# A change to a kernel

A Trainium2 kernel in Tile for eight cores. Each change is traced through the code before it is run; then its result is given, and at the end why.

## The inputs

From the reference program:

~~~python
D_MODEL = 1024
BATCH = 1
SEQ = 512
DEPTH = 1
GRID_W = 64
N_MEM = 256
EPS = 1e-6
ATT_HEADS = 8
ATT_KV_HEADS = 2
ATT_HEAD_DIM = 64
ATT_WIDTH = ATT_HEADS * ATT_HEAD_DIM
KV_WIDTH = ATT_KV_HEADS * ATT_HEAD_DIM
ROPE_THETA = 10000.0
Q_BLOCK = 128
SGU_GROUPS = 4
SGU_WIDTH = 512
SGU_GROUP_CH = SGU_WIDTH // SGU_GROUPS
SGU_CHUNK = 128
IN_COLS = ATT_WIDTH + 2 * KV_WIDTH + 2 * SGU_WIDTH + 2 * D_MODEL
X_HEADS = 4
X_HEAD_DIM = 128
X_WIDTH = X_HEADS * X_HEAD_DIM
N_GROUPS = 4
EXPERTS_PER_GROUP = 4
N_EXPERTS = N_GROUPS * EXPERTS_PER_GROUP
TOP_K = 2
D_EXPERT = 512
kernel_name = "hybrid_gated_gqa_gmlp_hmoe_encoder"
_drawn_inputs = setup_float32
def setup_float32(seed: int = 0) -> dict:
    key = jax.random.key(0)
    ks = iter(jax.random.split(key, 40))
    L = DEPTH
    f32 = jnp.float32
    def nrm(shape, scale):
        return jax.random.normal(next(ks), shape, f32) * scale
    def gain(shape):
        return 1.0 + 0.1 * jax.random.normal(next(ks), shape, f32)
    return {
        'x': nrm((BATCH, SEQ, D_MODEL), 1.0),
        'mem': nrm((BATCH, N_MEM, D_MODEL), 1.0),
        'g_mix': gain((L, D_MODEL)),
        'w_in': nrm((L, D_MODEL, IN_COLS), D_MODEL ** -0.5),
        'g_q': gain((L, ATT_HEAD_DIM)),
        'g_k': gain((L, ATT_HEAD_DIM)),
        'w_att_out': nrm((L, ATT_WIDTH, D_MODEL), ATT_WIDTH ** -0.5),
        'sgu_ln_g': gain((L, SGU_WIDTH)),
        'sgu_ln_b': nrm((L, SGU_WIDTH), 0.02),
        'w_s': nrm((L, SGU_GROUPS, SGU_CHUNK, SGU_CHUNK), 0.5 * SGU_CHUNK ** -0.5),
        'b_s': 1.0 + nrm((L, SGU_GROUPS, SGU_CHUNK), 0.1),
        'w_sgu_out': nrm((L, SGU_WIDTH, D_MODEL), SGU_WIDTH ** -0.5),
        'w_out': nrm((L, D_MODEL, D_MODEL), D_MODEL ** -0.5),
        'g_cross': gain((L, D_MODEL)),
        'g_mem': gain((L, D_MODEL)),
        'w_cq': nrm((L, D_MODEL, X_WIDTH), D_MODEL ** -0.5),
        'w_ckv': nrm((L, D_MODEL, 2 * X_WIDTH), D_MODEL ** -0.5),
        'w_co': nrm((L, X_WIDTH, D_MODEL), X_WIDTH ** -0.5),
        'g_moe': gain((L, D_MODEL)),
        'w_rg': nrm((L, D_MODEL, N_GROUPS), D_MODEL ** -0.5),
        'b_rg': nrm((L, N_GROUPS), 0.01),
        'w_re': nrm((L, D_MODEL, N_EXPERTS), D_MODEL ** -0.5),
        'b_re': nrm((L, N_EXPERTS), 0.01),
        'w_gate': nrm((L, N_EXPERTS, D_MODEL, D_EXPERT), D_MODEL ** -0.5),
        'w_up': nrm((L, N_EXPERTS, D_MODEL, D_EXPERT), D_MODEL ** -0.5),
        'w_down': nrm((L, N_EXPERTS, D_EXPERT, D_MODEL), D_EXPERT ** -0.5),
        'g_final': gain((D_MODEL,)),
    }
def setup_float32(seed=0):
    import zlib
    import numpy as np
    out = dict(_drawn_inputs(seed))
    spreads = {}
    factors = {'g_q': 7.466,
     'g_k': 7.169,
     'sgu_ln_b': 6.183,
     'g_cross': 4.043,
     'b_rg': 20.104,
     'b_re': 12.583}
    for name, (base, spread) in spreads.items():
        noise = np.random.default_rng([zlib.crc32(name.encode()), seed]).standard_normal(out[name].shape)
        drawn = base * np.exp(spread * noise) if base else spread * noise
        out[name] = __import__('jax').numpy.asarray(drawn.astype(out[name].dtype))
    for name, factor in factors.items():
        out[name] = (out[name] * factor).astype(out[name].dtype)
    return out
def setup_inputs():
    return {k: jnp.asarray(v).astype(jnp.bfloat16) for k, v in setup_float32(0).items()}
~~~

## The kernel

This version passes the check below. Parts that the changes do not touch are left out, as marked.

~~~python
import contextlib
import numpy as np
import concourse.bass as bass
from concourse import mybir
AF = mybir.ActivationFunctionType
OP = mybir.AluOpType
AX = mybir.AxisListType
BF = mybir.dt.bfloat16
F32 = mybir.dt.float32
FR = mybir.dt.float32r
G8 = [list(range(8))]
C8 = ("core_a", "core_b", "hbm")
EPS = 1e-6
CAP = 128
def input_shard_spec():
    return {
        "w_ckv": (None, None, C8),
        "sgu_ln_g": (None, C8),
        "sgu_ln_b": (None, C8),
        "w_s": (None, ("core_a", "core_b"), None, None),
        "b_s": (None, ("core_a", "core_b"), None),
        "w_gate": (None, C8, None, None),
        "w_up": (None, C8, None, None),
        "w_down": (None, C8, None, None),
    }
def _rope_tables():
    pos = np.arange(512)
    row = (pos // 64).astype(np.float32)
    col = (pos % 64).astype(np.float32)
    inv = (10000.0 ** (-np.arange(16, dtype=np.float32) / 16)).astype(np.float32)
    ang = np.concatenate([row[:, None] * inv, col[:, None] * inv], axis=1)
    t = np.stack([np.cos(ang) * 8.0, np.sin(ang) * 8.0], axis=1).astype(np.float32)
    return np.ascontiguousarray(t.reshape(4, 128, 2, 32).transpose(1, 0, 2, 3))
def kernel(tc, ins, outs):
    nc = tc.nc
    V, A, P, T, SP = nc.vector, nc.scalar, nc.gpsimd, nc.tensor, nc.sync
    with contextlib.ExitStack() as es:
        sb = es.enter_context(tc.sbuf_pool(name="sb", bufs=1))
        dbl = es.enter_context(tc.sbuf_pool(name="dbl", bufs=2))
        pp = es.enter_context(tc.psum_pool(name="pp", bufs=5))
        pr = es.enter_context(tc.psum_pool(name="pr", bufs=1))
        E_ = mybir.EngineType
# ... lines 43 to 45 left out
        def load(out, src, after=None, depth=3):
            d = SP.dma_start(out=out, in_=src)
            if len(flow) >= depth:
                tc.add_manual_dep(d.ins, flow[-depth].ins.name, sync_dep, reason="paced loads")
            if after is not None:
                tc.add_manual_dep(d.ins, after.ins.name, sync_dep, reason="exchange goes first")
            flow.append(d)
            return d
        nosync = mybir.DependencyInfo(mybir.DependencyClass.NoSync, mybir.DependencyReason.DATA)
        last_pool = []
        def po(inst):
            if last_pool:
                tc.add_manual_dep(inst.ins, last_pool[-1].ins.name, nosync, reason="GpSimd order")
            last_pool.append(inst)
            return inst
        def warm(n):
            for _ in range(n):
                mm(wbank[:], ident[:], wz[:], True, True)
        def S(name, shape, dt=BF, tag=None):
            return sb.tile(list(shape), dt, name=name, tag=tag or name)
        def D(name, shape, dt=F32, tag=None):
            return dbl.tile(list(shape), dt, name=name, tag=tag or name.rstrip("0123456789"))
        def PS(name, shape, dt=F32):
            return pp.tile(list(shape), dt, name=name, tag="ps")
        def coll(dst, src, st, **kw):
            with tc.collective(replica_groups=G8, shared_outs=[dst], sems=1, stream=st) as cc:
                (recv,) = cc.sems
                n = cc.remote_dma_broadcast_einops(dst, src, remote_sem=recv, **kw)
                po(cc.last_trigger)
                cc.wait_inc(recv, n, acquire=[dst])
        def mm(out, l, r, start, stop):
            T.matmul(out, l, r, start=start, stop=stop, skip_group_check=True)
        def rsq(ap, p, n):
            po(P.tensor_tensor(ap, ap, nhalf[0:p, 0:n], OP.pow))
        def ptr3(ap, n):
            return ap.unsqueeze(2).to_broadcast([128, ap.shape[1], n])
        wbank = pr.tile([128, 512], F32, name="wbank", tag="wbank")
        ident = S("ident", [128, 128])
        P.memset(ident[:], 1.0)
        P.affine_select(out=ident[:], in_=ident[:], compare_op=OP.is_equal, fill=0.0, base=0, pattern=[[-1, 128]], channel_multiplier=1)
        gm8 = S("gm8", [8, 128])
        A.dma_start(out=gm8[:], in_=ins["g_mix"][0].rearrange("(k p) -> k p", p=128))
        x = ins["x"][0]
        xt = [S(f"xt{i}", [128, 1024]) for i in range(4)]
        for i in range(4):
            SP.dma_start(out=xt[i][:], in_=x[i * 128:(i + 1) * 128, :])
        pid = SP.partition_id()
        wv = ins["w_in"][0].rearrange("(k p) c -> p k c", p=128)
        wA = S("wA", [128, 5, 8, 64])
        offs = [pid * 64, pid // 4 * 64 + 512, pid * 64 + 1280, pid // 4 * 64 + 640, pid * 64 + 768]
        for n in range(5):
            SP.dma_start(out=wA[:, n], in_=wv[:, :, bass.ds(offs[n], 64)])
        wG = S("wG", [128, 8, 256])
        SP.dma_start(out=wG[:], in_=wv[:, :, bass.ds(pid * 256 + 1792, 256)])
        rope_d = nc.inline_tensor(_rope_tables(), name="rope_tab")
        rope = S("rope", [128, 4, 2, 32], F32)
        gqk = S("gqk", [128, 2, 64])
        A.dma_start(out=gqk[:, 0], in_=ins["g_q"][0:1, :].partition_broadcast(128))
        A.dma_start(out=gqk[:, 1], in_=ins["g_k"][0:1, :].partition_broadcast(128))
        A.dma_start(out=rope[:], in_=rope_d[:])
        nhalf = S("nhalf", [128, 8], F32)
# ... lines 107 to 113 left out
        wsr = S("wsr", [128, 128])
        SP.dma_start(out=wsr[:], in_=ins["w_s"][0, 0])
        bsc = S("bsc", [128, 1])
        SP.dma_start(out=bsc[:], in_=ins["b_s"][0].rearrange("o p -> p o"))
        gsw = S("gsw", [128, 2, 64])
        gv2 = gqk[:].rearrange("p a (j t) -> p a j t", t=2)
        gs2 = gsw[:].rearrange("p a (j t) -> p a j t", t=2)
        po(P.tensor_scalar(gs2[:, :, :, 0], gv2[:, :, :, 1], -1.0, None, OP.mult))
        po(P.tensor_copy(gs2[:, :, :, 1], gv2[:, :, :, 0]))
        TA = S("TA", [128, 4, 2, 64], F32)
        TB = S("TB", [128, 4, 2, 64], F32)
        for a in range(2):
            for n, (tab, gg) in enumerate(((TA, gqk), (TB, gsw))):
                for t in range(2):
                    po(P.tensor_tensor(tab[:, :, a].rearrange("p i (j t) -> p i j t", t=2)[:, :, :, t], rope[:, :, n],
                                       gg[:, a].rearrange("p (j t) -> p j t", t=2)[:, :, t].unsqueeze(1).to_broadcast([128, 4, 32]), OP.mult))
        gv = S("gv", [32, 128])
        for n, nm in enumerate(["g_cross", "g_moe", "g_mem"]):
            SP.dma_start(out=gv[n * 8:n * 8 + 8, :], in_=ins[nm][0].rearrange("(k p) -> k p", p=128))
        SP.dma_start(out=gv[24:32, :], in_=ins["g_final"].rearrange("(k p) -> k p", p=128))
        mt = [S(f"mt{i}", [128, 1024]) for i in range(2)]
        for i in range(2):
            load(mt[i][:], ins["mem"][0, i * 128:(i + 1) * 128, :])
        wckv = S("wckv", [128, 8, 128])
        load(wckv[:], ins["w_ckv"][0].rearrange("(k p) c -> p k c", p=128))
        wAS = S("wAS", [128, 8, 1024])
        for h in range(4):
            for nm, p0 in (("w_att_out", 0), ("w_sgu_out", 64)):
                load(wAS[p0:p0 + 64, 2 * h:2 * h + 2], ins[nm][0, 128 * h:128 * h + 128].rearrange("(k p) c -> p k c", p=64))
        xown = S("xown", [64, 1024])
        SP.dma_start(out=xown[:], in_=x[bass.ds(pid * 64, 64), :])
        wOut = S("wOut", [128, 8, 1024])
        def load_out(h, after=None):
            load(wOut[:, h:h + 1], ins["w_out"][0, 128 * h:128 * h + 128].rearrange("(k p) c -> p k c", p=128), after=after)
        for h in range(6):
            load_out(h)
        idr = S("idr", [128, 128], FR)
        V.tensor_copy(idr[:], ident[:])
        wz = S("wz", [128, 512])
        V.memset(wz[:], 0.0)
        onr = S("onr", [128, 128], FR)
        V.tensor_scalar(onr[:], ident[:], 0.0, 1.0, OP.mult, OP.add)
        ones = S("ones", [128, 128])
        V.memset(ones[:], 1.0)
        gps = PS("gps", [128, 8], BF)
        T.transpose(gps[:], gm8[:], ident[:8, :8])
        gmx = S("gmx", [128, 8], F32)
        V.tensor_copy(gmx[:], gps[:])
        xT = S("xT", [128, 8, 512], FR)
        ss = S("ss", [128, 4], F32)
        def sumsq(eng, i):
            jk = D(f"jk{i}", [128, 1024], BF, tag="jk")
            if eng is A:
                A.activation(jk[:], xt[i][:], AF.Square, accum_out=ss[:, i:i + 1])
            else:
                V.scalar_tensor_tensor(jk[:], xt[i][:], 1.0, xt[i][:], OP.mult, OP.mult, accum_out=ss[:, i:i + 1])
        wB = S("wB", [128, 8, 5, 64], FR)
        def conv(eng, n):
            return (eng.copy if eng is A else eng.tensor_copy)(wB[:, :, n], wA[:, n])
        for i in range(4):
            ps = PS(f"tx{i}", [128, 8, 128], BF)
            for k in range(8):
                T.transpose(ps[:, k], xt[i][:, k * 128:(k + 1) * 128], ident[:])
            V.tensor_tensor(xT[:, :, i * 128:(i + 1) * 128], ps[:], ptr3(gmx[:], 128), OP.mult)
        sumsq(A, 0)
        conv(A, 0)
        sumsq(A, 1)
        conv(A, 1)
        sumsq(A, 2)
        conv(A, 4)
        sumsq(A, 3)
        po(conv(P, 2))
        po(conv(P, 3))
        warm(5)
        mx_ = S("mx_", [128, 4], F32)
        V.tensor_scalar(mx_[:], ss[:], 1.0 / 1024, EPS, OP.mult, OP.add)
        e64 = S("e64", [128, 4], F32)
        V.tensor_scalar(e64[:], mx_[:], 64 * EPS, None, OP.mult)
        rsm = S("rsm", [128, 4], F32)
        po(P.tensor_tensor(rsm[:], mx_[:], nhalf[:, 0:4], OP.pow))
        wH = S("wH", [128, 8, 256], FR)
        rsh = S("rsh", [128, 4], F32)
        po(P.tensor_scalar(rsh[:], rsm[:], 0.5, None, OP.mult))
        po(P.tensor_copy(wH[:, 0:4], wG[:, 0:4]))
        gsv = S("gsv", [128, 4, 64], F32)
        gu = S("gu", [128, 4, 64])
        vb = S("vb", [128, 4, 64])
        st = S("st", [128, 4, 2], F32)
        ssq = S("ssq", [128, 4, 2], F32)
        qk = S("qk", [128, 4, 2, 64], FR)
        t1s = []
        def normed(i, a):
            V.tensor_tensor(qk[:, i, a], t1s[i][:, a], ssq[:, i, a:a + 1].to_broadcast([128, 64]), OP.mult)
        for i in range(4):
# ... lines 208 to 210 left out
            t1 = dbl.tile([128, 2, 64], F32, name=f"t1{i}", tag="t1", bufs=4)
# ... lines 212 to 218 left out
            for a in (1, 0):
                jq = D(f"js{i}{a}", [128, 64], BF, tag="jq")
                A.activation(jq[:], z[:, a * 64:a * 64 + 64], AF.Square, accum_out=ssq[:, i, a:a + 1])
            A.activation(gsv[:, i], z[:, 128:192], AF.Gelu_apprx_tanh, scale=rsm[:, i:i + 1], accum_out=st[:, i, 0:1])
            A.activation(gu[:, i], z[:, 256:320], AF.Gelu_apprx_tanh, scale=rsm[:, i:i + 1])
            A.activation(vb[:, i], z[:, 192:256], AF.Copy, scale=rsm[:, i:i + 1])
            V.tensor_tensor(t1[:], t1[:], t2[:], OP.add)
            t1s.append(t1)
            if i % 2 == 1:
                V.tensor_tensor(ssq[:, i - 1:i + 1], ssq[:, i - 1:i + 1], e64[:, i - 1:i + 1].unsqueeze(2).to_broadcast([128, 2, 2]), OP.add)
                rsq(ssq[:, i - 1:i + 1].rearrange("p a b -> p (a b)"), 128, 4)
                if i == 1:
                    po(P.tensor_copy(wH[:, 4:8], wG[:, 4:8]))
            if i == 2:
                for a in (1, 0):
                    normed(0, a)
                    normed(1, a)
        A.activation(dum[:], nhalf[:], AF.Exp)
        for i in range(4):
            jv = D(f"jv{i}", [128, 64], tag="jv")
            V.scalar_tensor_tensor(jv[:], gsv[:, i], 1.0, gsv[:, i], OP.mult, OP.mult, accum_out=st[:, i, 1:2])
        stR = S("stR", [128, 8, 8], F32)
        coll(stR[:], st[:].rearrange("p i a -> p (i a)"), "st", repeat="R p f -> S p R f")
        wsT = S("wsT", [128, 128])
        gps2 = PS("gps2", [128, 32], BF)
        gT = S("gT", [128, 32], F32)
        qT = S("qT", [64, 512], FR)
        kT = S("kT", [64, 512], FR)
        tq = pr.tile([128, 512], FR, name="tq", tag="res0")
        tk = pr.tile([128, 512], FR, name="tk", tag="res1")
        def turned(b, a, dst, ps, cp):
            sl = slice(b * 256, b * 256 + 256)
            for i in (2 * b, 2 * b + 1):
                T.transpose(ps[0:64, i * 128:(i + 1) * 128], qk[:, i, a], idr[:])
            cp(dst[:, sl], ps[0:64, sl])
        gth = [S(f"gth{b}", [128, 2, 256]) for b in range(2)]
        def gate_mm(i, z):
            for k in range(8):
                mm(z, xT[:, k, i * 128:(i + 1) * 128], wH[:, k], k == 0, k == 7)
        def gate_act(i, z):
            A.activation(gth[i // 2][:, i % 2], z, AF.Tanh, scale=rsh[:, i:i + 1])
        zg0 = PS("zg0", [128, 2, 256])
        gate_mm(0, zg0[:, 0])
        turned(0, 1, kT, tk, A.copy)
        turned(0, 0, qT, tq, V.tensor_copy)
        gate_mm(1, zg0[:, 1])
        gate_act(0, zg0[:, 0])
        gate_act(1, zg0[:, 1])
        T.transpose(gps2[:], gv[:], ident[:32, :32])
        V.tensor_copy(gT[:], gps2[:])
        def gcol(n):
            return gT[:, n * 8:(n + 1) * 8]
        wckg = S("wckg", [128, 8, 128])
        po(P.tensor_tensor(wckg[:], wckv[:], ptr3(gcol(2), 128), OP.mult))
        zg1 = PS("zg1", [128, 256])
        gate_mm(2, zg1[:])
        gate_act(2, zg1[:])
        for a in (1, 0):
            normed(2, a)
            normed(3, a)
        turned(1, 1, kT, tk, A.copy)
        turned(1, 0, qT, tq, V.tensor_copy)
        snd1 = S("snd1", [128, 8, 2, 64])
        snd2 = S("snd2", [128, 8, 64])
        PT = S("PT", [128, 4, 512])
        osg = S("osg", [128, 4, 128])
        oP = pr.tile([128, 4, 64], F32, name="oP", tag="res0")
        ssx, pes, sms, nms = [], [], [], []
        for i in range(4):
            s = PS(f"s{i}", [128, 512])
            mm(s[:], qT[:, i * 128:(i + 1) * 128], kT[:], True, True)
            ssx.append(s)
        zg2 = pr.tile([128, 256], F32, name="zg2", tag="res1")
        gate_mm(3, zg2[:])
        def att_m(i):
            nm = D(f"nm{i}", [128, 1], tag="nm")
            V.tensor_reduce(nm[:], ssx[i][:], AX.X, OP.max)
            V.tensor_scalar(nm[:], nm[:], -0.125, None, OP.mult)
            pe = D(f"pe{i}", [128, 512], BF, tag="pe")
            sm = dbl.tile([128, 1], F32, name=f"sm{i}", tag="sm", bufs=4)
            A.activation(pe[:], ssx[i][:], AF.Exp, bias=nm[:], scale=0.125, accum_out=sm[:])
            pes.append(pe)
            sms.append(sm)
        def att_n(i):
            tp = PS(f"pt{i}", [128, 4, 128], BF)
            for j in range(4):
                T.transpose(tp[:, j], pes[i][:, j * 128:(j + 1) * 128], ident[:])
            A.copy(PT[:, :, i * 128:(i + 1) * 128], tp[:])
        def att_v(i):
            for j in range(4):
                mm(oP[:, i], PT[:, j, i * 128:(i + 1) * 128], vb[:, j], j == 0, j == 3)
        def att_o(i):
            V.reciprocal(sms[i][:], sms[i][:])
            V.tensor_scalar(osg[:, i, 0:64], oP[:, i], sms[i][:], None, OP.mult)
        s4 = S("s4", [128, 8], F32)
        mu2 = S("mu2", [128, 4], F32)
        var = S("var", [128, 4], F32)
        vn0 = S("vn0", [128, 4, 64], F32)
        vn = S("vn", [128, 4, 64])
        sts = s4[:].rearrange("p (i a) -> p i a", a=2)
        att_m(0)
        att_m(1)
        gate_act(3, zg2[:])
        att_n(0)
        V.tensor_reduce(s4[:], stR[:].rearrange("p r f -> p f r"), AX.X, OP.add)
        V.tensor_scalar(s4[:], s4[:], 1.0 / 512, None, OP.mult)
        V.tensor_tensor(mu2[:], sts[:, :, 0], sts[:, :, 0], OP.mult)
        V.tensor_tensor(var[:], sts[:, :, 1], mu2[:], OP.subtract)
        V.tensor_scalar(var[:], var[:], 0.0, EPS, OP.max, OP.add)
        rsq(var[:], 128, 4)
        po(P.tensor_tensor(vn0[:], gsv[:], sts[:, :, 0:1].to_broadcast([128, 4, 64]), OP.subtract))
        po(P.tensor_tensor(vn0[:], vn0[:], lng[:].unsqueeze(1).to_broadcast([128, 4, 64]), OP.mult))
        att_m(2)
        att_v(0)
        att_n(1)
        att_m(3)
        att_v(1)
        att_n(2)
        wps = pr.tile([128, 128], BF, name="wps", tag="res1")
        T.transpose(wps[:], wsr[:], ident[:])
        V.tensor_copy(wsT[:], wps[:])
        att_v(2)
        att_n(3)
        for i in range(4):
            V.scalar_tensor_tensor(vn[:, i], vn0[:, i], var[:, i:i + 1], lnb[:], OP.mult, OP.add)
        att_v(3)
        vm = pr.tile([128, 256], F32, name="vm", tag="res1")
        mm(vm[:], wsT[:], vn[:].rearrange("p a c -> p (a c)"), True, True)
        bsf = S("bsf", [128, 1], F32)
        V.tensor_copy(bsf[:], bsc[:])
        for i in range(4):
            att_o(i)
        V.scalar_tensor_tensor(osg[:, :, 64:128], vm[:].rearrange("p (a c) -> p a c", c=64), bsf[:], gu[:], OP.add, OP.mult)
        sT = PS("sT", [128, 512], BF)
        for i in range(4):
            T.transpose(sT[:, i * 128:(i + 1) * 128], osg[:, i], ident[:])
        o_ready = V.tensor_copy(snd2[:].rearrange("p s t -> p (s t)"), sT[:])
        rcv2 = S("rcv2", [128, 8, 64])
        coll(rcv2[:], snd2[:], "o", rearrange="R p S t -> S p R t")
        for a in range(2):
            ps = PS(f"gt{a}", [128, 512], BF)
            for i in range(4):
                T.transpose(ps[:, i * 128:(i + 1) * 128], gth[i // 2][:, i % 2, a * 128:(a + 1) * 128], ident[:])
            V.tensor_scalar(snd1[:, :, a], ps[:].rearrange("p (s t) -> p s t", t=64), 0.5, 0.5, OP.mult, OP.add)
        rcv1 = S("rcv1", [128, 8, 2, 64])
        coll(rcv1[:], snd1[:], "g", rearrange="R p S a t -> S p R a t")
        for h in range(6, 8):
            load_out(h)
        wCq = S("wCq", [128, 8, 512])
        wCo = S("wCo", [128, 4, 1024])
        for h in range(2):
            load(wCq[:, 4 * h:4 * h + 4], ins["w_cq"][0, 512 * h:512 * h + 512].rearrange("(k p) c -> p k c", p=128), after=o_ready if h == 0 else None)
        for h in range(2):
            load(wCo[:, 2 * h:2 * h + 2], ins["w_co"][0, 256 * h:256 * h + 256].rearrange("(k p) c -> p k c", p=128))
        selt = np.zeros((8, 1, 32), np.float32)
        for c in range(8):
            selt[c, 0, 2 * c] = 1.0
            selt[c, 0, 16 + 2 * c + 1] = 1.0
        sel_d = nc.inline_tensor(selt, name="sel_tab")
        sel = S("sel", [128, 2, 16], F32)
        SP.dma_start(out=sel[:].rearrange("p a b -> p (a b)"),
                     in_=sel_d[bass.ds(pid, 1)].rearrange("o p f -> (o p) f").partition_broadcast(128))
        brt = S("brt", [64, 20])
        SP.dma_start(out=brt[:, 0:4], in_=ins["b_rg"][0:1, :].partition_broadcast(64))
# ... lines 383 to 387 left out
        wu = S("wu", [128, 2, 8, 512], tag="xT")
        def load_exp(w, nm, e, after=None):
            n = w.shape[2] // 4
            for h in range(4):
                load(w[:, e, h * n:h * n + n], ins[nm][0, e, h * n * 128:(h + 1) * n * 128].rearrange("(k p) f -> p k f", p=128), after=after)
                after = None
# ... lines 394 to 396 left out
        P.memset(utri[:], 1.0)
        P.affine_select(out=utri[:], in_=utri[:], compare_op=OP.is_gt, fill=0.0, base=0, pattern=[[1, 128]], channel_multiplier=-1)
        onem = S("onem", [128, 1])
        P.memset(onem[:], 1.0 / 1024)
        iot = S("iot", [128, 128])
        P.iota(iot[:], pattern=[[1, 128]], base=1, channel_multiplier=0, allow_small_or_imprecise_dtypes=True)
        mss = S("mss", [128, 2], F32)
        jm = [D(f"mjk{i}", [128, 1024], BF, tag="jk") for i in range(2)]
        mT = S("mT", [128, 8, 256], tag="wA")
        res = [pr.tile([128, 4, 64], F32, name=f"res{b}", tag=f"res{b}") for b in range(2)]
        for ct in range(8):
            mm(res[ct // 4][:, ct % 4], xown[:, ct * 128:(ct + 1) * 128], ident[:64, :64], ct % 4 == 0, False)
        for i in range(2):
            ps = PS(f"mtp{i}", [128, 8, 128], BF)
            for k in range(8):
                T.transpose(ps[:, k], mt[i][:, k * 128:(k + 1) * 128], ident[:])
            (A.copy if i == 0 else V.tensor_copy)(mT[:, :, i * 128:(i + 1) * 128], ps[:])
        for i in range(2):
            A.activation(jm[i][:], mt[i][:], AF.Square, accum_out=mss[:, i:i + 1])
        warm(2)
        m1 = S("m1", [128, 8, 64], F32, tag="TB")
        m2 = S("m2", [128, 8, 64], F32, tag="xt1")
        mg = S("mg", [128, 8, 64])
# ... lines 420 to 422 left out
        for h in range(2):
            ya = PS(f"ya{h}", [128, 4, 64])
            yb = PS(f"yb{h}", [128, 4, 64])
            for k in range(8):
                for c4 in range(4):
                    ct = 4 * h + c4
                    mm(ya[:, c4], wAS[0:64, k, ct * 128:(ct + 1) * 128], rcv2[0:64, k], k == 0 and c4 == 0, k == 7)
                    mm(yb[:, c4], wAS[64:128, k, ct * 128:(ct + 1) * 128], rcv2[64:128, k], k == 0 and c4 == 0, k == 7)
            hs_ = slice(4 * h, 4 * h + 4)
            V.tensor_tensor(m1[:, hs_], ya[:], gts[:, 4 * h:4 * h + 4], OP.mult)
            V.tensor_tensor(m2[:, hs_], yb[:], gts[:, 8 + 4 * h:12 + 4 * h], OP.mult)
            V.tensor_tensor(mg[:, hs_], m1[:, hs_], m2[:, hs_], OP.add)
        V.tensor_scalar(mss[:], mss[:], 1.0 / 1024, EPS, OP.mult, OP.add)
        rsq(mss[:], 128, 2)
        mdg = S("mdg", [128, 2, 128], FR)
        for i in range(2):
            A.activation(mdg[:, i], ident[:], AF.Copy, scale=mss[:, i:i + 1])
        mrp = PS("mrp", [128, 256])
        kvp = PS("kvp", [128, 256])
        for k in range(8):
            mm(kvp[:], wckg[:, k], mT[:, k], k == 0, k == 7)
        for i in range(2):
            mm(mrp[:, i * 128:(i + 1) * 128], onr[:], mdg[:, i], True, True)
        mrs = S("mrs", [128, 256], F32)
        A.copy(mrs[:], mrp[:])
        V.tensor_tensor(kvs[:], kvp[:], mrs[:], OP.mult)
        coll(kv[:], kvs[:], "kv", repeat="R p f -> S p R f")
        for k in range(4):
            for ct in range(8):
                mm(res[ct // 4][:, ct % 4], wOut[:, k, ct * 128:(ct + 1) * 128], mg[:, k], False, False)
        for b in range(2):
            for k in range(4, 8):
                for c4 in range(4):
                    ct = 4 * b + c4
                    mm(res[b][:, c4], wOut[:, k, ct * 128:(ct + 1) * 128], mg[:, k], False, k == 7)
        def split(g, dg_, dq):
            def xg_(b):
                V.tensor_tensor(dg_[:, 4 * b:4 * b + 4], res[b][:], g[:, 4 * b:4 * b + 4].unsqueeze(2).to_broadcast([128, 4, 64]), OP.mult)
            def xq_(b):
                A.activation(dq[:, 4 * b:4 * b + 4], res[b][:], AF.Square)
            xg_(0)
            xg_(1)
            xq_(0)
            xq_(1)
# ... lines 467 to 543 left out
        hall = S("hall", [128, 4, 1024], tag="wAS")
# ... lines 545 to 571 left out
        V.tensor_scalar(c0[:], mef, m8[:, 0:1], None, OP.is_equal)
        V.tensor_scalar(den[:], e1[:], 1.0, gsum[:], OP.add, OP.mult)
        w0 = S("w0", [64, 1], F32)
        V.reciprocal(w0[:], den[:])
        V.tensor_scalar(c1[:], mef, m8[:, 1:2], e1[:], OP.is_equal, OP.mult)
        V.tensor_tensor(c0[:], c0[:], c1[:], OP.add)
        c_ready = V.tensor_scalar(cs[:, 0:16], c0[:], w0[:], None, OP.mult)
        cw = S("cw", [128, 4, 18], F32)
        coll(cw[:], cs[:], "c", repeat="R (q j) f -> S (R q) j f", sizes=dict(j=4))
        A.activation(dum[:], nhalf[:], AF.Silu)
        wd = S("wd", [128, 2, 4, 1024], tag="wOut")
        warm(13)
        load_exp(wg, "w_gate", 1, after=c_ready)
        load_exp(wu, "w_up", 1)
        load_exp(wd, "w_down", 0)
        load_exp(wd, "w_down", 1)
        wt = S("wt", [128, 4, 2, 16], F32)
        wo = S("wo", [128, 4, 2], F32)
        for e in range(2):
            V.tensor_tensor(wt[:, :, e], cw[:, :, 0:16], sel[:, e].unsqueeze(1).to_broadcast([128, 4, 16]), OP.mult)
        V.tensor_reduce(wo[:], wt[:], AX.X, OP.add)
        msk = S("msk", [128, 4, 2])
        V.tensor_scalar(msk[:], wo[:], 0.0, None, OP.is_gt)
        pos = PS("pos", [128, 4, 2])
        mm(pos[:].rearrange("p j e -> p (j e)"), utri[:], msk[:].rearrange("p j e -> p (j e)"), True, False)
        for j in range(3):
            n = 3 - j
            mm(pos[:, j + 1:4], ones[:], msk[:, j:j + 1].to_broadcast([128, n, 2]), False, j == 2)
        psel = S("psel", [128, 4, 2], F32)
        V.scalar_tensor_tensor(psel[:], pos[:], 1.0, msk[:], OP.add, OP.mult)
        wm = S("wm", [128, 4, 2])
        P.tensor_tensor(wm[:], wo[:], cw[:, :, 17:18].to_broadcast([128, 4, 2]), OP.mult)
        Pr = S("Pr", [128, 4, 2, CAP], tag="rope")
        for j in (2, 3, 0, 1):
            for e in range(2):
                (P if j == 2 and e == 0 or j == 3 and e == 1 else V).tensor_scalar(Pr[:, j, e], iot[:, 0:CAP], psel[:, j, e:e + 1], cw[:, j, 16:17], OP.is_equal, OP.mult)
        xe = S("xe", [128, 8, 2, CAP])
        for d2 in range(4):
            ps = PS(f"ga{d2}", [128, 2, 2 * CAP])
            for dd in range(2):
                dt = 2 * d2 + dd
                for j in (0, 1, 2, 3):
                    mm(ps[:, dd], hall[:, j, dt * 128:(dt + 1) * 128], Pr[:, j].rearrange("p e c -> p (e c)"), j == 0, j == 3)
            dst = xe[:, 2 * d2:2 * d2 + 2].rearrange("p a e c -> p a (e c)")
            if d2 % 2 == 0:
                V.tensor_copy(dst, ps[:])
            else:
                A.copy(dst, ps[:])
        ye = S("ye", [128, 2, 1024], tag="PT")
        PwT = S("PwT", [128, 2, 512], tag="snd1")
        gus = []
        sw = S("sw", [128, 2], F32)
        wps_ = PS("swp", [128, 2])
        for e in range(2):
            tp = PS(f"pw{e}", [128, 4, 128], BF)
            for j in range(4):
                T.transpose(tp[:, j], Pr[:, j, e], ident[:])
            V.tensor_copy(PwT[:, e], tp[:].rearrange("p a b -> p (a b)"))
            for j in range(4):
                mm(wps_[:, e:e + 1], Pr[:, j, e], wm[:, j, e:e + 1], j == 0, j == 3)
# ... lines 632 to 698 left out
~~~

## The check

Each version is built for the chip and then run in the instruction-level simulator with its race detector on. The run must end, and the outputs must be finite and agree with the reference within bounds. A version can fail by a data race, a semaphore race, a deadlock, NaN or inf, wrong values, a read of memory that it has not written, or a refusal by the build. The simulator fills memory that was never written with NaN and refuses most reads of bytes that still belong to an earlier tile. Tile gives a tile its slot at its first write; tiles of one tag take their slots in the order in which the code first writes them, while other ready work may be reordered; a deadlock over slots is found when the kernel is built.

## Change 1, to the kernel above

~~~diff
--- before.py
+++ after.py
@@ -90,6 +90,7 @@
         for i in range(4):
             SP.dma_start(out=xt[i][:], in_=x[i * 128:(i + 1) * 128, :])
         pid = SP.partition_id()
+        vid = V.partition_id()
         wv = ins["w_in"][0].rearrange("(k p) c -> p k c", p=128)
         wA = S("wA", [128, 5, 8, 64])
         offs = [pid * 64, pid // 4 * 64 + 512, pid * 64 + 1280, pid // 4 * 64 + 640, pid * 64 + 768]
@@ -122,11 +123,16 @@
         po(P.tensor_copy(gs2[:, :, :, 1], gv2[:, :, :, 0]))
         TA = S("TA", [128, 4, 2, 64], F32)
         TB = S("TB", [128, 4, 2, 64], F32)
+        wB = S("wB", [128, 8, 5, 64], FR)
+        def conv(eng, n):
+            return (eng.copy if eng is A else eng.tensor_copy)(wB[:, :, n], wA[:, n])
         for a in range(2):
             for n, (tab, gg) in enumerate(((TA, gqk), (TB, gsw))):
                 for t in range(2):
                     po(P.tensor_tensor(tab[:, :, a].rearrange("p i (j t) -> p i j t", t=2)[:, :, :, t], rope[:, :, n],
                                        gg[:, a].rearrange("p (j t) -> p j t", t=2)[:, :, t].unsqueeze(1).to_broadcast([128, 4, 32]), OP.mult))
+            if a == 0:
+                po(conv(P, 2))
         gv = S("gv", [32, 128])
         for n, nm in enumerate(["g_cross", "g_moe", "g_mem"]):
             SP.dma_start(out=gv[n * 8:n * 8 + 8, :], in_=ins[nm][0].rearrange("(k p) -> k p", p=128))
@@ -145,7 +151,7 @@
         wOut = S("wOut", [128, 8, 1024])
         def load_out(h, after=None):
             load(wOut[:, h:h + 1], ins["w_out"][0, 128 * h:128 * h + 128].rearrange("(k p) c -> p k c", p=128), after=after)
-        for h in range(6):
+        for h in range(3):
             load_out(h)
         idr = S("idr", [128, 128], FR)
         V.tensor_copy(idr[:], ident[:])
@@ -167,23 +173,19 @@
                 A.activation(jk[:], xt[i][:], AF.Square, accum_out=ss[:, i:i + 1])
             else:
                 V.scalar_tensor_tensor(jk[:], xt[i][:], 1.0, xt[i][:], OP.mult, OP.mult, accum_out=ss[:, i:i + 1])
-        wB = S("wB", [128, 8, 5, 64], FR)
-        def conv(eng, n):
-            return (eng.copy if eng is A else eng.tensor_copy)(wB[:, :, n], wA[:, n])
         for i in range(4):
             ps = PS(f"tx{i}", [128, 8, 128], BF)
             for k in range(8):
                 T.transpose(ps[:, k], xt[i][:, k * 128:(k + 1) * 128], ident[:])
             V.tensor_tensor(xT[:, :, i * 128:(i + 1) * 128], ps[:], ptr3(gmx[:], 128), OP.mult)
+        conv(V, 3)
+        conv(V, 4)
         sumsq(A, 0)
         conv(A, 0)
         sumsq(A, 1)
         conv(A, 1)
         sumsq(A, 2)
-        conv(A, 4)
         sumsq(A, 3)
-        po(conv(P, 2))
-        po(conv(P, 3))
         warm(5)
         mx_ = S("mx_", [128, 4], F32)
         V.tensor_scalar(mx_[:], ss[:], 1.0 / 1024, EPS, OP.mult, OP.add)
@@ -224,15 +226,16 @@
             A.activation(vb[:, i], z[:, 192:256], AF.Copy, scale=rsm[:, i:i + 1])
             V.tensor_tensor(t1[:], t1[:], t2[:], OP.add)
             t1s.append(t1)
-            if i % 2 == 1:
-                V.tensor_tensor(ssq[:, i - 1:i + 1], ssq[:, i - 1:i + 1], e64[:, i - 1:i + 1].unsqueeze(2).to_broadcast([128, 2, 2]), OP.add)
-                rsq(ssq[:, i - 1:i + 1].rearrange("p a b -> p (a b)"), 128, 4)
+            lo_ = {1: 0, 2: 2, 3: 3}.get(i)
+            if lo_ is not None:
+                n_ = i + 1 - lo_
+                V.tensor_tensor(ssq[:, lo_:i + 1], ssq[:, lo_:i + 1], e64[:, lo_:i + 1].unsqueeze(2).to_broadcast([128, n_, 2]), OP.add)
+                rsq(ssq[:, lo_:i + 1].rearrange("p a b -> p (a b)"), 128, 2 * n_)
                 if i == 1:
                     po(P.tensor_copy(wH[:, 4:8], wG[:, 4:8]))
-            if i == 2:
-                for a in (1, 0):
-                    normed(0, a)
-                    normed(1, a)
+        for a in (1, 0):
+            normed(0, a)
+            normed(1, a)
         A.activation(dum[:], nhalf[:], AF.Exp)
         for i in range(4):
             jv = D(f"jv{i}", [128, 64], tag="jv")
@@ -240,7 +243,7 @@
         stR = S("stR", [128, 8, 8], F32)
         coll(stR[:], st[:].rearrange("p i a -> p (i a)"), "st", repeat="R p f -> S p R f")
         wsT = S("wsT", [128, 128])
-        gps2 = PS("gps2", [128, 32], BF)
+        gps2 = pr.tile([128, 32], BF, name="gps2", tag="wbank")
         gT = S("gT", [128, 32], F32)
         qT = S("qT", [64, 512], FR)
         kT = S("kT", [64, 512], FR)
@@ -261,65 +264,59 @@
         gate_mm(0, zg0[:, 0])
         turned(0, 1, kT, tk, A.copy)
         turned(0, 0, qT, tq, V.tensor_copy)
-        gate_mm(1, zg0[:, 1])
-        gate_act(0, zg0[:, 0])
-        gate_act(1, zg0[:, 1])
-        T.transpose(gps2[:], gv[:], ident[:32, :32])
-        V.tensor_copy(gT[:], gps2[:])
-        def gcol(n):
-            return gT[:, n * 8:(n + 1) * 8]
-        wckg = S("wckg", [128, 8, 128])
-        po(P.tensor_tensor(wckg[:], wckv[:], ptr3(gcol(2), 128), OP.mult))
-        zg1 = PS("zg1", [128, 256])
-        gate_mm(2, zg1[:])
-        gate_act(2, zg1[:])
         for a in (1, 0):
             normed(2, a)
             normed(3, a)
+        gate_mm(1, zg0[:, 1])
         turned(1, 1, kT, tk, A.copy)
         turned(1, 0, qT, tq, V.tensor_copy)
+        gate_act(0, zg0[:, 0])
+        gate_act(1, zg0[:, 1])
         snd1 = S("snd1", [128, 8, 2, 64])
         snd2 = S("snd2", [128, 8, 64])
         PT = S("PT", [128, 4, 512])
         osg = S("osg", [128, 4, 128])
         oP = pr.tile([128, 4, 64], F32, name="oP", tag="res0")
-        ssx, pes, sms, nms = [], [], [], []
+        ssx, pes = [], []
         for i in range(4):
             s = PS(f"s{i}", [128, 512])
             mm(s[:], qT[:, i * 128:(i + 1) * 128], kT[:], True, True)
             ssx.append(s)
-        zg2 = pr.tile([128, 256], F32, name="zg2", tag="res1")
-        gate_mm(3, zg2[:])
+        sms = S("sms", [128, 4], F32)
+        zg1 = pr.tile([128, 2, 256], F32, name="zg1", tag="res1")
+        gate_mm(2, zg1[:, 0])
+        gate_mm(3, zg1[:, 1])
+        T.transpose(gps2[:], gv[:], ident[:32, :32])
+        def gcol(n):
+            return gT[:, n * 8:(n + 1) * 8]
+        wckg = S("wckg", [128, 8, 128])
         def att_m(i):
             nm = D(f"nm{i}", [128, 1], tag="nm")
             V.tensor_reduce(nm[:], ssx[i][:], AX.X, OP.max)
             V.tensor_scalar(nm[:], nm[:], -0.125, None, OP.mult)
             pe = D(f"pe{i}", [128, 512], BF, tag="pe")
-            sm = dbl.tile([128, 1], F32, name=f"sm{i}", tag="sm", bufs=4)
-            A.activation(pe[:], ssx[i][:], AF.Exp, bias=nm[:], scale=0.125, accum_out=sm[:])
+            A.activation(pe[:], ssx[i][:], AF.Exp, bias=nm[:], scale=0.125, accum_out=sms[:, i:i + 1])
             pes.append(pe)
-            sms.append(sm)
-        def att_n(i):
+        def att_n(i, cp):
             tp = PS(f"pt{i}", [128, 4, 128], BF)
             for j in range(4):
                 T.transpose(tp[:, j], pes[i][:, j * 128:(j + 1) * 128], ident[:])
-            A.copy(PT[:, :, i * 128:(i + 1) * 128], tp[:])
+            cp(PT[:, :, i * 128:(i + 1) * 128], tp[:])
         def att_v(i):
             for j in range(4):
                 mm(oP[:, i], PT[:, j, i * 128:(i + 1) * 128], vb[:, j], j == 0, j == 3)
-        def att_o(i):
-            V.reciprocal(sms[i][:], sms[i][:])
-            V.tensor_scalar(osg[:, i, 0:64], oP[:, i], sms[i][:], None, OP.mult)
+        mT = S("mT", [128, 8, 256], tag="wA")
+        def mem_t(i):
+            ps = PS(f"mtp{i}", [128, 8, 128], BF)
+            for k in range(8):
+                T.transpose(ps[:, k], mt[i][:, k * 128:(k + 1) * 128], ident[:])
+            return lambda: A.copy(mT[:, :, i * 128:(i + 1) * 128], ps[:])
         s4 = S("s4", [128, 8], F32)
         mu2 = S("mu2", [128, 4], F32)
         var = S("var", [128, 4], F32)
         vn0 = S("vn0", [128, 4, 64], F32)
         vn = S("vn", [128, 4, 64])
         sts = s4[:].rearrange("p (i a) -> p i a", a=2)
-        att_m(0)
-        att_m(1)
-        gate_act(3, zg2[:])
-        att_n(0)
         V.tensor_reduce(s4[:], stR[:].rearrange("p r f -> p f r"), AX.X, OP.add)
         V.tensor_scalar(s4[:], s4[:], 1.0 / 512, None, OP.mult)
         V.tensor_tensor(mu2[:], sts[:, :, 0], sts[:, :, 0], OP.mult)
@@ -328,27 +325,38 @@
         rsq(var[:], 128, 4)
         po(P.tensor_tensor(vn0[:], gsv[:], sts[:, :, 0:1].to_broadcast([128, 4, 64]), OP.subtract))
         po(P.tensor_tensor(vn0[:], vn0[:], lng[:].unsqueeze(1).to_broadcast([128, 4, 64]), OP.mult))
+        att_m(0)
+        att_m(1)
+        att_n(0, A.copy)
         att_m(2)
+        att_m(3)
+        mc0 = mem_t(0)
+        att_n(1, V.tensor_copy)
         att_v(0)
-        att_n(1)
-        att_m(3)
+        att_n(2, V.tensor_copy)
         att_v(1)
-        att_n(2)
+        mc1 = mem_t(1)
+        att_n(3, V.tensor_copy)
+        gate_act(2, zg1[:, 0])
+        gate_act(3, zg1[:, 1])
+        att_v(2)
+        mc0()
+        mc1()
+        V.tensor_copy(gT[:], gps2[:])
+        po(P.tensor_tensor(wckg[:], wckv[:], ptr3(gcol(2), 128), OP.mult))
         wps = pr.tile([128, 128], BF, name="wps", tag="res1")
         T.transpose(wps[:], wsr[:], ident[:])
         V.tensor_copy(wsT[:], wps[:])
-        att_v(2)
-        att_n(3)
         for i in range(4):
             V.scalar_tensor_tensor(vn[:, i], vn0[:, i], var[:, i:i + 1], lnb[:], OP.mult, OP.add)
-        att_v(3)
+        bsf = S("bsf", [128, 1], F32)
+        V.tensor_copy(bsf[:], bsc[:])
+        V.reciprocal(sms[:], sms[:])
         vm = pr.tile([128, 256], F32, name="vm", tag="res1")
         mm(vm[:], wsT[:], vn[:].rearrange("p a c -> p (a c)"), True, True)
-        bsf = S("bsf", [128, 1], F32)
-        V.tensor_copy(bsf[:], bsc[:])
-        for i in range(4):
-            att_o(i)
+        att_v(3)
         V.scalar_tensor_tensor(osg[:, :, 64:128], vm[:].rearrange("p (a c) -> p a c", c=64), bsf[:], gu[:], OP.add, OP.mult)
+        V.tensor_tensor(osg[:, :, 0:64], oP[:], sms[:].unsqueeze(2).to_broadcast([128, 4, 64]), OP.mult)
         sT = PS("sT", [128, 512], BF)
         for i in range(4):
             T.transpose(sT[:, i * 128:(i + 1) * 128], osg[:, i], ident[:])
@@ -362,12 +370,12 @@
             V.tensor_scalar(snd1[:, :, a], ps[:].rearrange("p (s t) -> p s t", t=64), 0.5, 0.5, OP.mult, OP.add)
         rcv1 = S("rcv1", [128, 8, 2, 64])
         coll(rcv1[:], snd1[:], "g", rearrange="R p S a t -> S p R a t")
-        for h in range(6, 8):
-            load_out(h)
+        for h in range(3, 8):
+            load_out(h, after=o_ready if h == 4 else None)
         wCq = S("wCq", [128, 8, 512])
         wCo = S("wCo", [128, 4, 1024])
         for h in range(2):
-            load(wCq[:, 4 * h:4 * h + 4], ins["w_cq"][0, 512 * h:512 * h + 512].rearrange("(k p) c -> p k c", p=128), after=o_ready if h == 0 else None)
+            load(wCq[:, 4 * h:4 * h + 4], ins["w_cq"][0, 512 * h:512 * h + 512].rearrange("(k p) c -> p k c", p=128))
         for h in range(2):
             load(wCo[:, 2 * h:2 * h + 2], ins["w_co"][0, 256 * h:256 * h + 256].rearrange("(k p) c -> p k c", p=128))
         selt = np.zeros((8, 1, 32), np.float32)
@@ -402,18 +410,19 @@
         P.iota(iot[:], pattern=[[1, 128]], base=1, channel_multiplier=0, allow_small_or_imprecise_dtypes=True)
         mss = S("mss", [128, 2], F32)
         jm = [D(f"mjk{i}", [128, 1024], BF, tag="jk") for i in range(2)]
-        mT = S("mT", [128, 8, 256], tag="wA")
+        for i in range(2):
+            A.activation(jm[i][:], mt[i][:], AF.Square, accum_out=mss[:, i:i + 1])
+        V.tensor_scalar(mss[:], mss[:], 1.0 / 1024, EPS, OP.mult, OP.add)
+        rsq(mss[:], 128, 2)
+        mdg = S("mdg", [128, 2, 128], FR)
+        for i in range(2):
+            A.activation(mdg[:, i], ident[:], AF.Copy, scale=mss[:, i:i + 1])
         res = [pr.tile([128, 4, 64], F32, name=f"res{b}", tag=f"res{b}") for b in range(2)]
         for ct in range(8):
             mm(res[ct // 4][:, ct % 4], xown[:, ct * 128:(ct + 1) * 128], ident[:64, :64], ct % 4 == 0, False)
-        for i in range(2):
-            ps = PS(f"mtp{i}", [128, 8, 128], BF)
-            for k in range(8):
-                T.transpose(ps[:, k], mt[i][:, k * 128:(k + 1) * 128], ident[:])
-            (A.copy if i == 0 else V.tensor_copy)(mT[:, :, i * 128:(i + 1) * 128], ps[:])
-        for i in range(2):
-            A.activation(jm[i][:], mt[i][:], AF.Square, accum_out=mss[:, i:i + 1])
-        warm(2)
+        kvp = PS("kvp", [128, 256])
+        for k in range(8):
+            mm(kvp[:], wckg[:, k], mT[:, k], k == 0, k == 7)
         m1 = S("m1", [128, 8, 64], F32, tag="TB")
         m2 = S("m2", [128, 8, 64], F32, tag="xt1")
         mg = S("mg", [128, 8, 64])
@@ -432,15 +441,7 @@
             V.tensor_tensor(m1[:, hs_], ya[:], gts[:, 4 * h:4 * h + 4], OP.mult)
             V.tensor_tensor(m2[:, hs_], yb[:], gts[:, 8 + 4 * h:12 + 4 * h], OP.mult)
             V.tensor_tensor(mg[:, hs_], m1[:, hs_], m2[:, hs_], OP.add)
-        V.tensor_scalar(mss[:], mss[:], 1.0 / 1024, EPS, OP.mult, OP.add)
-        rsq(mss[:], 128, 2)
-        mdg = S("mdg", [128, 2, 128], FR)
-        for i in range(2):
-            A.activation(mdg[:, i], ident[:], AF.Copy, scale=mss[:, i:i + 1])
         mrp = PS("mrp", [128, 256])
-        kvp = PS("kvp", [128, 256])
-        for k in range(8):
-            mm(kvp[:], wckg[:, k], mT[:, k], k == 0, k == 7)
         for i in range(2):
             mm(mrp[:, i * 128:(i + 1) * 128], onr[:], mdg[:, i], True, True)
         mrs = S("mrs", [128, 256], F32)
@@ -580,43 +581,39 @@
         coll(cw[:], cs[:], "c", repeat="R (q j) f -> S (R q) j f", sizes=dict(j=4))
         A.activation(dum[:], nhalf[:], AF.Silu)
         wd = S("wd", [128, 2, 4, 1024], tag="wOut")
-        warm(13)
+        warm(19)
         load_exp(wg, "w_gate", 1, after=c_ready)
         load_exp(wu, "w_up", 1)
         load_exp(wd, "w_down", 0)
         load_exp(wd, "w_down", 1)
-        wt = S("wt", [128, 4, 2, 16], F32)
-        wo = S("wo", [128, 4, 2], F32)
-        for e in range(2):
-            V.tensor_tensor(wt[:, :, e], cw[:, :, 0:16], sel[:, e].unsqueeze(1).to_broadcast([128, 4, 16]), OP.mult)
-        V.tensor_reduce(wo[:], wt[:], AX.X, OP.add)
+        wo = cw[:, :, bass.ds(vid * 2, 2)]
         msk = S("msk", [128, 4, 2])
-        V.tensor_scalar(msk[:], wo[:], 0.0, None, OP.is_gt)
+        V.tensor_scalar(msk[:], wo, 0.0, None, OP.is_gt)
         pos = PS("pos", [128, 4, 2])
         mm(pos[:].rearrange("p j e -> p (j e)"), utri[:], msk[:].rearrange("p j e -> p (j e)"), True, False)
         for j in range(3):
             n = 3 - j
             mm(pos[:, j + 1:4], ones[:], msk[:, j:j + 1].to_broadcast([128, n, 2]), False, j == 2)
+        warm(4)
         psel = S("psel", [128, 4, 2], F32)
         V.scalar_tensor_tensor(psel[:], pos[:], 1.0, msk[:], OP.add, OP.mult)
         wm = S("wm", [128, 4, 2])
-        P.tensor_tensor(wm[:], wo[:], cw[:, :, 17:18].to_broadcast([128, 4, 2]), OP.mult)
         Pr = S("Pr", [128, 4, 2, CAP], tag="rope")
-        for j in (2, 3, 0, 1):
+        for j in range(4):
             for e in range(2):
-                (P if j == 2 and e == 0 or j == 3 and e == 1 else V).tensor_scalar(Pr[:, j, e], iot[:, 0:CAP], psel[:, j, e:e + 1], cw[:, j, 16:17], OP.is_equal, OP.mult)
+                (P if j == 3 else V).tensor_scalar(Pr[:, j, e], iot[:, 0:CAP], psel[:, j, e:e + 1], cw[:, j, 16:17], OP.is_equal, OP.mult)
+        V.tensor_tensor(wm[:], wo, cw[:, :, 17:18].to_broadcast([128, 4, 2]), OP.mult)
         xe = S("xe", [128, 8, 2, CAP])
+        gas = [PS(f"ga{d2}", [128, 2, 2 * CAP]) for d2 in range(4)]
+        for j in range(4):
+            for dt in range(8):
+                mm(gas[dt // 2][:, dt % 2], hall[:, j, dt * 128:(dt + 1) * 128], Pr[:, j].rearrange("p e c -> p (e c)"), j == 0 and dt % 2 == 0, j == 3)
         for d2 in range(4):
-            ps = PS(f"ga{d2}", [128, 2, 2 * CAP])
-            for dd in range(2):
-                dt = 2 * d2 + dd
-                for j in (0, 1, 2, 3):
-                    mm(ps[:, dd], hall[:, j, dt * 128:(dt + 1) * 128], Pr[:, j].rearrange("p e c -> p (e c)"), j == 0, j == 3)
             dst = xe[:, 2 * d2:2 * d2 + 2].rearrange("p a e c -> p a (e c)")
             if d2 % 2 == 0:
-                V.tensor_copy(dst, ps[:])
+                V.tensor_copy(dst, gas[d2][:])
             else:
-                A.copy(dst, ps[:])
+                A.copy(dst, gas[d2][:])
         ye = S("ye", [128, 2, 1024], tag="PT")
         PwT = S("PwT", [128, 2, 512], tag="snd1")
         gus = []
~~~

### Trace

1. The hunks in order.
 - `vid = V.partition_id()`: a core index held by VectorE.
 - `wB` and `conv` move up. `conv(P, 2)` sits inside the TA/TB loop, 3 and 4 go to V, and 0 and 1 stay on A.
 - `load_out` first covers 3 blocks. The other 5 come later, with h=4 after `o_ready`.
 - The ssq groups become rows 0..1, 2, 3. `normed(0)` and `normed(1)` follow the loop.
 - `gps2` leaves tag "ps" for `pr` tag "wbank", which has one slot.
 - The gates become `zg0` (ps) and `zg1` [128,2,256] (res1). `sms` becomes one [128,4] tile.
 - The mem transposes `mtp0`/`mtp1` move among the attention steps. `mT` (tag wA) is written by A only.
 - `kvp`, the mss work and `mdg` move ahead of ya/yb, and `warm(2)` goes.
 - `sel`, `wt` and `wo` are replaced by a dynamic slice of `cw`. `warm` becomes 19, with an extra 4.
 - The `ga` tiles are four live at once, with j as the outer loop.

2. wB. The reads are `wA[:, n]` for n=0,1 (A), 2 (P), 3,4 (V), so all five are written once, as before. `wB` is allocated before its first writer. The P copy goes through `po`, after the a=0 table products, and needs only the wA load. This closes on `po(conv(P, 2))`, `conv(V, 3)`, `conv(V, 4)`.

3. ssq. i=0: `.get(0)` is None. i=1: lo_=0, n_=2, and rsq is on 4 columns. i=2: lo_=2, n_=1, 2 columns. i=3: lo_=3, n_=1, 2 columns. Every row gets e64 once and the power once. `nhalf` has 8 columns, enough. `t1` has bufs=4, so the four t1 tiles wait for `normed` without slot pressure. `normed(0/1)` precede `turned(0, ...)`, and `normed(2/3)` precede `turned(1, ...)`.

4. Loads. Blocks 0..2, then 3..7, cover the eight wOut slices. Does h=4 waiting on `o_ready` close a loop? `o_ready` needs sT, hence attention, st and the gate inputs. Its SP loads are written earlier and wait on none of blocks 4..7. The removed `after` on wCq is covered by code order and pacing, and is not a correctness edge. Closed.

5. gps2 in tag "wbank". The slot's first owner is `wbank`, written by `warm(5)` and later by `warm(19)` and `warm(4)`. The `gps2` transpose is traced between them. A tile's release depends on all of its accessors, so gps2's first write waits for the last warm matmul in the code. Is there a cycle? The chain behind gps2 is `gT`, `wckg`, then by `po` order the "o" trigger, rcv2, and through the rest to cw. A cycle needs a late warm matmul to depend on something in that chain. Each is `mm(wbank[:], ident[:], wz[:], True, True)`: its operands are ident and wz, written at the start, and an earlier write of wbank. No manual dependency is attached in `warm`. These matmuls are therefore ready work that can be placed ahead of the blocked transpose. After them wbank is released, gps2 is written, and V copies it to gT.

6. The same place with order fixed the other way. If TensorE had to keep traced order, warm(19) would sit behind matmuls needing rcv2, which needs the "o" trigger, wckg, gT and gps2: a deadlock at build. Nothing printed fixes TensorE order; `po` exists because GpSimd order is not kept by default. Other wbank uses might stand in left-out lines; calls of `warm` there would be as free as these. The question closes on the operands of `warm`, with this the largest residual risk.

7. Attention slots. The five "ps" slots in first-write order: zg0, s0, s1, s2, s3, pt0, mtp0, pt1, pt2, mtp1, pt3, sT. pt0 takes zg0's bank after `gate_act(1)`. mtp0 takes s0's after exp 0, pt1 takes s1's. pt2, mtp1 and pt3 then take banks freed by the exps or by the copies; pt0 is freed by `A.copy`. mtp0 and mtp1 stay live until `mc0`/`mc1`; three other banks circulate. `pe` has two slots: pe2 needs pt0's transposes, pe3 needs pt1's. `att_n(1)` is traced after `att_m(3)`, but it needs pe1 and s1's bank only, neither of which waits on exp 3. No cycle.

8. res0 and res1. res1 runs tk, zg1, wps, vm, res1. zg1 starts after kT's last copy; both gate reads precede wps in code. Two start flags hit zg1's bank, but the groups are complete one after the other, and the Trainium skill's PSUM page says a start clears bits, not data, so half 0 survives. `oP` groups run i=0..3 in sequence likewise.

9. sms. The four exps write columns 0..3 through accum_out, before the one reciprocal. The product reads `oP` (PSUM) and a broadcast of `sms` (SBUF): one PSUM tensor input, legal for VectorE. osg columns 0..63 and 64..127 are both written before the sT transposes.

10. mT and kvp. mT takes wA's slot after all five convs. kvp reads wckg and mT, both traced earlier. Live banks: kvp, ya0, yb0, ya1, yb1 are five; mrp takes ya0's after m1's first product, which does not need mrp. mdg needs `mss` after rsq, traced before it. Closed.

11. The dynamic slice. `wo = cw[:, :, bass.ds(vid * 2, 2)]` gives columns 2c and 2c+1: core 0 gets 0..1, core 3 gets 6..7, core 7 gets 14..15. The old table set 2c and 16+2c+1, the same experts. Columns 0:16 arrive by the "c" exchange. Both readers, `msk` and `wm`, are on V, whose index it is; `wm` moved from P to V. The shape [128,4,2] matches both. `sel` is loaded and not read, harmless.

12. ga. Each tile is 2·256 fp32 = 2048 bytes, one bank. At j=0, dt=0 starts bank 0 and clears its bits; dt=1 has no start and overwrites columns 256..511 because their bits are clear. j=1, 2 and 3 add. dt=6 and 7 do the same in the last bank. The two open groups share one clear on the first matmul, the idiom the PSUM page allows, with disjoint columns. The skill has matmuls complete in issue order on TensorE.

13. ga slots: four ga, plus pos until psel. pw0 takes the fifth, and swp waits for ga0's evacuation into xe, which needs neither. Pr j=3 is on P and read last. All eight Pr pieces are written.

14. Weighing. No overlap, flag or index breaks on the printed lines. The riskiest new access is gps2's write into wbank's single slot, a possible slot deadlock; it closes because every later warm matmul depends only on `ident` and `wz`. The forecast is a pass, with deadlock as the alternative.

Verdict before the run: it passes the check (chance of passing: 64 in 100).

### Result

The version deadlocked.

~~~text
concourse.bass_interp.DeadlockException: Deadlock detected!
Tile hall_1083 (needed by I-1085, InstRemoteDMABroadcastHostgenTriggerAnt from kernel.py::71) is waiting for a slot of tag 'wAS' of pool 'sb' (bufs=1); all of that tag's slots are held by wAS_177.
Tile gps2_394 (needed by I-468, InstMatmult from kernel.py::289) is waiting for a slot of tag 'wbank' of pool 'pr' (bufs=1); all of that tag's slots are held by wbank_108.
If the tiles on a line above must be live at the same time, raise bufs= for their tag or give some of them another tag.
Core 0, ins I-495, InstMatmult from kernel.py::303 deadlocked waiting for instruction I-468, InstMatmult from kernel.py::289 to start in instruction I-495
Core 0, ins I-496, InstMatmult from kernel.py::303 deadlocked waiting for instruction I-495, InstMatmult from kernel.py::303 to start in instruction I-496
Core 0, ins I-497, InstMatmult from kernel.py::303 deadlocked waiting for instruction I-496, InstMatmult from kernel.py::303 to start in instruction I-497
Core 0, ins I-499, InstTensorCopy from kernel.py::304 deadlocked waiting for instruction I-495, InstMatmult from kernel.py::303 to complete in instruction I-499
Core 0, ins I-499, InstTensorCopy from kernel.py::304 deadlocked waiting for instruction I-497, InstMatmult from kernel.py::303 to complete in instruction I-499
Core 0, ins I-499, InstTensorCopy from kernel.py::304 deadlocked waiting for instruction I-496, InstMatmult from concourse/ker
~~~

## Trying a fix

Step 6 found it: I-495 (line 303, `T.transpose(tp[:, j], ...)`) waits for I-468 (line 289) to start, so TensorE keeps order. `gps2_394` waits on `wbank_108`, which later `warm` calls hold. `wAS_177` and `hall_1083` are downstream. Returning `gps2` to "ps" adds no PSUM bank.

~~~diff
--- before.py
+++ after.py
@@ -244,5 +244,5 @@
         coll(stR[:], st[:].rearrange("p i a -> p (i a)"), "st", repeat="R p f -> S p R f")
         wsT = S("wsT", [128, 128])
-        gps2 = pr.tile([128, 32], BF, name="gps2", tag="wbank")
+        gps2 = PS("gps2", [128, 32], BF)
         gT = S("gT", [128, 32], F32)
         qT = S("qT", [64, 512], FR)
~~~

`gps2` now takes the slot of `zg0` after `gate_act(1)`, a wait on earlier work only. With `gps2`, `mtp0` and `mtp1` held until late, two of five slots still carry `pt0` to `pt3`, each freed by its copy; `pe` closes because each exp needs only transposes before it. The remaining risk is a later fault that this deadlock hid, in the reordered `ga` groups, the slice by `vid`, or left-out lines. A pass is more likely. Chance of passing: 80 in 100.

The patched version passed the check.

The run confirms that `gps2` in tag "ps" removes the slot cycle for the check; the patched version was not run on a chip. Two sentences above need correcting. The message shows that I-495 stands behind I-468, not that TensorE always keeps the traced order. And exp 3 needs the slot of `pe1`, which is freed by the transposes of `att_n(1)`, traced after `att_m(3)`; this closes because those transposes wait for nothing that exp 3 makes. The patch cures the fault and gives up one part of the change: from its transpose to the late `gT` copy, `gps2` again occupies one of the five rotating slots. Moving `V.tensor_copy(gT[:], gps2[:])` nearer the transpose would shorten that hold.

## Why change 1 failed

A tile is released only after all its accessors, and here, as the message shows, the blocked first write of `gps2` on TensorE holds back the matmuls placed behind it. The first half comes from Tile's release rule, the second from the waits in the message. So `gps2` waits for the late `warm` matmuls, and they wait behind its transpose. The printed part of the message shows no wait of a `warm` matmul; that last link is inferred from the slot that `wbank_108` still holds, and the passing patch, which changes only the tag of `gps2`, bears it out. Before the change, `PS("gps2", ...)` protected these lines: the tile shared no slot with `wbank`, so the late `warm` calls could keep that bank throughout.

On a chip. The build stops while the instructions are being ordered, so no program exists and nothing reaches a chip.

The trace in hindsight. Step 5 found the pair and then closed it wrongly: "These matmuls are therefore ready work that can be placed ahead of the blocked transpose." It assumed, without a check, that operands ready from the start let `warm(19)` and `warm(4)` overtake a transpose traced before them. Step 6 wrote out the deadlock and set it aside with "Nothing printed fixes TensorE order", inferring that from `po` on another engine.

Reordering of ready work is a freedom of the scheduler, no guarantee that a slot will be freed. The printed code showed `bufs=1` for `pr`, and `wbank` accesses on both sides of the `gps2` transpose.

Step 14 named the right place as the riskiest and rested its pass on step 5. Steps 7 and 12 hold. In the patched version `gps2` joins the order of step 7 between `s3` and `pt0`, and the five slots still suffice.

To carry over. When a tile is moved to another tag, check whether the tile whose slot it must take is still accessed later in the code than the new tile's first write. Such an access is safe only if it can run while that write is blocked. On the same engine it may be queued behind the blocked write, so do not count on the scheduler moving it ahead, even if its operands are ready; on another engine, follow what it waits for.
